# A change to a kernel

A Trainium2 kernel in Tile. Each change is traced through the code before it is run; then its result is given, and at the end why.

## The inputs

From the reference program:

~~~python
D_MODEL = 1024
BATCH = 1
SEQ = 256
DEPTH = 2
GRID_W = 64
CTX_LEN = 256
N_EVEN = (DEPTH + 1) // 2
N_ODD = DEPTH // 2
N_MOD = 6
EPS = 1e-6
FOURIER_HEADS = 4
FOURIER_HEAD_DIM = D_MODEL // 8
FOURIER_WIDTH = FOURIER_HEADS * FOURIER_HEAD_DIM
CONV_HEADS = 4
CONV_WIDTH = D_MODEL // 2
CONV_K = 3
EVEN_IN = FOURIER_WIDTH + 3 * CONV_WIDTH
EVEN_MIX = FOURIER_WIDTH + CONV_WIDTH
POOL_WINDOWS = (2, 4, 8, 16)
POOL_GROUPS = 4
POOL_GROUP_DIM = D_MODEL // 8
POOL_WIDTH = POOL_GROUPS * POOL_GROUP_DIM
HEAD_DIM = 64
N_Q_HEADS = (D_MODEL // 2) // HEAD_DIM
N_KV_HEADS = N_Q_HEADS // 4
Q_PER_KV = N_Q_HEADS // N_KV_HEADS
ATTN_WIDTH = N_Q_HEADS * HEAD_DIM
KV_WIDTH = N_KV_HEADS * HEAD_DIM
ODD_IN = POOL_WIDTH + ATTN_WIDTH + 2 * KV_WIDTH
ODD_MIX = POOL_WIDTH + ATTN_WIDTH
WINDOW = 128
BLOCK = 128
ROPE_THETA = 10000.0
N_EXPERTS = 16
N_GROUPS = 4
EXPERTS_PER_GROUP = N_EXPERTS // N_GROUPS
TOP_K = 2
D_EXPERT = D_MODEL // 2
_drawn_inputs = setup_inputs
def setup_inputs(seed: int = 0) -> dict:
    key = jax.random.key(seed)
    ks = jax.random.split(key, 24)
    f32 = jnp.float32
    nrm = lambda k, shape, s: jax.random.normal(k, shape, f32) * s
    D = D_MODEL
    return {
        "x": nrm(ks[0], (BATCH, SEQ, D), 1.0),
        "c": nrm(ks[1], (BATCH, D), 1.0),
        "ctx": nrm(ks[2], (BATCH, CTX_LEN, D), 1.0),
        "c_ctx": nrm(ks[3], (D,), 1.0),
        "ada_w": nrm(ks[4], (DEPTH, D, N_MOD * D), 0.5 * D ** -0.5),
        "ada_b": nrm(ks[5], (DEPTH, N_MOD * D), 0.02),
        "norm_mix_g": 1.0 + nrm(ks[6], (DEPTH, D), 0.02),
        "norm_ffn_g": 1.0 + nrm(ks[7], (DEPTH, D), 0.02),
        "even_w_in": nrm(ks[8], (N_EVEN, D, EVEN_IN), D ** -0.5),
        "even_conv_w": nrm(ks[9], (N_EVEN, CONV_K, CONV_WIDTH), CONV_K ** -0.5),
        "even_w_out": nrm(ks[10], (N_EVEN, EVEN_MIX, D), EVEN_MIX ** -0.5),
        "odd_w_in": nrm(ks[11], (N_ODD, D, ODD_IN), D ** -0.5),
        "odd_pool_w": nrm(ks[12], (N_ODD, POOL_GROUPS, POOL_GROUP_DIM, POOL_GROUP_DIM), POOL_GROUP_DIM ** -0.5),
        "odd_pool_scale": 1.0 + nrm(ks[13], (N_ODD, POOL_WIDTH), 0.02),
        "odd_sink": nrm(ks[14], (N_ODD, N_Q_HEADS), 0.5),
        "odd_w_out": nrm(ks[15], (N_ODD, ODD_MIX, D), ODD_MIX ** -0.5),
        "router_w": nrm(ks[16], (D, N_EXPERTS), D ** -0.5),
        "router_b": nrm(ks[17], (N_EXPERTS,), 0.01),
        "moe_w_gate": nrm(ks[18], (DEPTH, N_EXPERTS, D, D_EXPERT), D ** -0.5),
        "moe_w_up": nrm(ks[19], (DEPTH, N_EXPERTS, D, D_EXPERT), D ** -0.5),
        "moe_w_down": nrm(ks[20], (DEPTH, N_EXPERTS, D_EXPERT, D), D_EXPERT ** -0.5),
        "final_g": 1.0 + nrm(ks[21], (D,), 0.02),
    }
def setup_inputs(seed=0):
    import zlib
    import numpy as np
    out = dict(_drawn_inputs(seed))
    spreads = {}
    factors = {}
    for name, (base, spread) in spreads.items():
        noise = np.random.default_rng([zlib.crc32(name.encode()), seed]).standard_normal(out[name].shape)
        drawn = base * np.exp(spread * noise) if base else spread * noise
        out[name] = __import__('jax').numpy.asarray(drawn.astype(out[name].dtype))
    for name, factor in factors.items():
        out[name] = (out[name] * factor).astype(out[name].dtype)
    return out
~~~

## The kernel

This version passes the check below. Parts that the changes do not touch are left out, as marked.

~~~python
import math
from contextlib import ExitStack
import concourse.bass as bass
import concourse.tile as tile
from concourse import mybir
from concourse.bass import ds
from concourse._compat import with_exitstack
from concourse.masks import make_identity
F32 = mybir.dt.float32
F32R = mybir.dt.float32r
I32 = mybir.dt.int32
AF = mybir.ActivationFunctionType
OP = mybir.AluOpType
AX = mybir.AxisListType
D = 1024
KD = 8
NE = 16
EPS = 1e-6
NEG = -1.0e30
OFF = 4096.0
CAP0 = 128
CAP1 = 128
RING = 6
EXTRA = 3
NPIECE = 5
C_TRI, C_ONE, C_IOR, C_END = 0, 128, 256, 384
C_SEL, C_IOP, C_IDT, C_RK, C_THR, C_SEND = 0, 2, 3, 7, 11, 15
class Parts:
    def __init__(self, pieces, width):
        self.pieces, self.width = pieces, width
    def _at(self, j, k):
        w = self.width
        n = 1024 // w
        t = self.pieces[k // n][j]
        return t[:, (k % n) * w:(k % n + 1) * w]
    def h(self, k):
        return self._at(0, k)
    def l(self, k):
        return self._at(1, k)
class Stream:
    def __init__(self, tc, ring, nring, npiece):
        self.nc, self.ring = tc.nc, ring
        self.nring, self.npiece = nring, npiece
        self.src, self.key, self.split = [], [], []
        self.tiles, self.parts = {}, {}
        self.queue = []
        self.loaded = self.taken = 0
        self.made = self.freed = 0
        self.free = [(ring, nring)] * nring
        self.owner = {}
    def add(self, key, parts, split):
        i = len(self.key)
        self.key.append(key)
        self.src.append(parts)
        self.split.append(split)
        if split:
            self.queue += [(i, 0), (i, 1)]
    def load(self, n=1 << 30):
        while n and self.free and self.loaded < len(self.src):
            i, n = self.loaded, n - 1
            pool, bufs = self.owner[i] = self.free.pop(0)
            t = pool.tile([128, 4, 512], F32, name="w", tag="w", bufs=bufs)
            for dst, src in self.src[i]:
                self.nc.sync.dma_start(dst(t), src)
            self.tiles[i] = t
            self.loaded += 1
    def more(self, pool, n):
        self.free += [(pool, n)] * n
        self.load()
    def _release(self, i):
        self.tiles.pop(i)
        self.free.append(self.owner.pop(i))
        self.load()
    def _prep(self, upto=None):
        while self.made < len(self.queue) and self.made - self.freed < self.npiece:
# ... lines 76 to 79 left out
            hi = self.ring.tile([128, 1024], F32R, name="whi", tag="whi", bufs=self.npiece)
            lo = self.ring.tile([128, 1024], F32R, name="wlo", tag="wlo", bufs=self.npiece)
# ... lines 82 to 86 left out
            if j == 1:
                self._release(i)
    def take(self, key, width=512):
        i = self.taken
        assert self.key[i] == key, (self.key[i], key)
        self.taken += 1
        if self.split[i]:
            self._prep()
            assert len(self.parts[i]) == 2, (key, self.made, self.freed)
            return Parts(self.parts[i], width)
        return self.tiles[i]
    def half(self):
        self.freed += 1
        self._prep()
    def done(self):
        i = self.taken - 1
        if self.split[i]:
            self.parts.pop(i)
            self.freed += 1
            self._prep()
        else:
            self._release(i)
            self._prep()
@with_exitstack
def backbone(ctx: ExitStack, tc: tile.TileContext, I, out, dbg=None):
    nc = tc.nc
    dbg = dbg or {}
    V, S, G, T, Q = nc.vector, nc.scalar, nc.gpsimd, nc.tensor, nc.sync
    cp = ctx.enter_context(tc.tile_pool(name="cp", bufs=1))
    ring = ctx.enter_context(tc.tile_pool(name="ring", bufs=1))
    sm = ctx.enter_context(tc.tile_pool(name="sm", bufs=2))
    rs = ctx.enter_context(tc.tile_pool(name="rs", bufs=1))
    psum = ctx.enter_context(tc.tile_pool(name="psum", bufs=1, space=bass.MemoryType.PSUM))
    dram = ctx.enter_context(tc.tile_pool(name="dram", bufs=1, space=bass.MemoryType.DRAM))
    def phase(name):
        return tc.tile_pool(name=name, bufs=1, reuse_waits="tile")
    def mm_t():
        return psum.tile([128, 512], F32, name="mm", tag="mm", bufs=4)
    def y_t():
        return psum.tile([128, 512], F32, name="yp", tag="yp", bufs=2)
    def tr_t():
        return psum.tile([128, 512], F32, name="tr", tag="tr", bufs=2)
    def dump(name, ap):
        if name in dbg:
            nc.sync.dma_start(dbg[name], ap)
    st = Stream(tc, ring, RING, NPIECE)
    def add_sq(key, w, r0, c0, split=True):
        st.add(key, [(lambda t: t, w[r0:r0 + 512, c0:c0 + 512].rearrange("(k p) f -> p k f", p=128))], split)
    def add_ada(l, i, half):
        for s in range(2):
            add_sq(("ada", l, i, half), I["ada_w"][l], s * 512, i * D + half * 512, False)
    def add_cols(key, w, c0):
        for s in range(2):
            add_sq(key, w, s * 512, c0)
    ewi, ewo = I["even_w_in"][0], I["even_w_out"][0]
    owi, owo = I["odd_w_in"][0], I["odd_w_out"][0]
    EV = [(0, 0), (1, 1024), (2, 1536), (3, 512)]
    ADA_EVEN = [(0, i, h) for i in (2, 3, 4, 5) for h in range(2)] + [(1, 1, 0)]
    ADA_ROUTE = [(1, 1, 1), (1, 0, 0), (1, 0, 1)]
    ADA_ODD = [(1, i, h) for i in (3, 4, 2) for h in range(2)]
    ADA_ROUTE1 = [(1, 5, 0), (1, 5, 1)]
    for half in range(2):
# ... lines 149 to 156 left out
    for half in range(2):
# ... lines 158 to 163 left out
    def add_moe(l):
        wg, wu, wd = I["moe_w_gate"][l], I["moe_w_up"][l], I["moe_w_down"][l]
        def dn(e):
            for half in range(2):
                add_sq(("d", l, e), wd[e], 0, half * 512)
        for e in range(NE):
            add_cols(("g", l, e), wg[e], 0)
            if e:
                dn(e - 1)
            add_cols(("u", l, e), wu[e], 0)
        dn(NE - 1)
# ... lines 175 to 181 left out
    for half in range(2):
        add_sq(("oo", half), owo, 0, half * 512)
    for half in range(2):
        v = owo[512:1024, half * 512:half * 512 + 512].rearrange("(j c d) n -> j d c n", j=2, c=4)
        st.add(("ooa", half), [((lambda t, j=j: t[j * 64:(j + 1) * 64]), v[j]) for j in range(2)], True)
    for p in ADA_ROUTE1:
        add_ada(*p)
    add_moe(1)
    idt = cp.tile([128, 128], F32, name="idt")
    make_identity(nc, idt)
    small = ExitStack()
    vp = small.enter_context(phase("vp"))
    vc = vp.tile([16, 128], F32, name="vc")
    S.dma_start(vc[0:8], I["c"].rearrange("b (k p) -> (b k) p", p=128))
    S.dma_start(vc[8:16], I["c_ctx"].rearrange("(k p) -> k p", p=128))
    csm = cp.tile([128, C_SEND], F32, name="csm")
    S.dma_start(csm, I["k_small"])
    v1 = vp.tile([128, 128], F32, name="v1")
    S.dma_start(v1[0:96], I["ada_b"].rearrange("l (k p) -> (l k) p", p=128))
# ... lines 201 to 204 left out
    H = [cp.tile([128, D], F32, name=f"H{c}", tag=f"H{c // 2}", bufs=2) for c in range(4)]
# ... lines 206 to 209 left out
    cst = cp.tile([128, C_END], F32, name="cst")
    rw = cp.tile([128, KD, NE], F32, name="rw")
    rb = cp.tile([128, NE], F32, name="rb")
    snk = cp.tile([128, 8], F32, name="snk")
    def late_loads():
        G.dma_start(cst, I["k_cst"])
        G.dma_start(rw, I["router_w"].rearrange("(k p) e -> p k e", p=128))
        G.dma_start(rb, I["router_b"].partition_broadcast(128))
        G.dma_start(snk, I["odd_sink"][0].partition_broadcast(128))
    tri = cst[:, C_TRI:C_TRI + 128]
    one = cst[:, C_ONE:C_ONE + 128]
    ior = cst[:, C_IOR:C_IOR + 128]
    sel2 = csm[:, C_SEL:C_SEL + 2]
    iop = csm[:, C_IOP:C_IOP + 1]
    idk = csm[:, C_IDT:C_IDT + 4]
    rk4 = csm[:, C_RK:C_RK + 4]
    thr = csm[:, C_THR:C_THR + 4]
    c1 = cp.tile([128, 128], F32, name="c1")
    c2 = cp.tile([128, 16], F32, name="c2")
    sT = cp.tile([128, KD, 32], F32, name="sT")
    V.memset(sT, 0.0)
    ps = tr_t()
    T.transpose(ps[:, 0:16], vc, idt[0:16, 0:16])
    for j in range(2):
        S.activation(sT[:, :, j], ps[:, 8 * j:8 * j + 8], AF.Silu)
    ps = tr_t()
    T.transpose(ps[:, 0:128], v1, idt)
    V.tensor_copy(c1, ps[:, 0:128])
    idr = cp.tile([128, 128], F32R, name="idr")
    V.tensor_copy(idr, idt)
    small.close()
    mcol = [cp.tile([128, 48, 2], F32, name=f"mcol{l}") for l in range(2)]
    mrow = [dram.tile([2, 48, 128], F32, name=f"mrow{l}") for l in range(2)]
    pend = []
    def flush():
        while pend:
            pend.pop(0)()
    def ada(l, i, half):
        pa = y_t()
        for s in range(2):
            t = st.take(("ada", l, i, half))
            for j in range(4):
                T.matmul(pa[32 * j:32 * j + 32, :], sT[:, s * 4 + j, :], t[:, j, :],
                         start=(s == 0), stop=(s == 1), skip_group_check=True)
            st.done()
        part = sm.tile([128, 512], F32, name="part", tag="part", bufs=2)
        S.activation(part, pa, AF.Copy)
        flush()
        def fin():
            pc = tr_t()
            for q in range(4):
                T.matmul(pc[:, 2 * q:2 * q + 2], part[:, q * 128:(q + 1) * 128], sel2, start=True, stop=True)
            k0 = i * 8 + half * 4
            m = mcol[l][:, k0:k0 + 4, :]
            V.tensor_add(m, pc[:, 0:8].rearrange("p (k c) -> p k c", c=2),
                         c1[:, 48 * l + k0:48 * l + k0 + 4, None].to_broadcast([128, 4, 2]))
            if i in (1, 4):
                gc = c1[:, 96 + 8 * l:104 + 8 * l] if i == 1 else c2[:, 8 * l:8 * l + 8]
                V.scalar_tensor_tensor(m, m, 1.0, gc[:, half * 4:half * 4 + 4, None].to_broadcast([128, 4, 2]),
                                       op0=OP.add, op1=OP.mult)
        pend.append(fin)
    def rows(l, i0, i1, ns):
        n = (i1 - i0) * 8
        for s in range(ns):
            pt = tr_t()
            T.transpose(pt[0:n, 0:128], mcol[l][:, i0 * 8:i1 * 8, s], idt)
            rt = sm.tile([32, 128], F32, name="rowt", tag="rowt", bufs=1)
            S.copy(rt[0:n], pt[0:n, 0:128])
            Q.dma_start(mrow[l][s, i0 * 8:i1 * 8], rt[0:n])
    def spread(dst, l, i, s):
        Q.dma_start(dst, mrow[l][s, i * 8:i * 8 + 8].rearrange("k d -> (k d)").partition_broadcast(128))
    def rstd_of(h, junk):
        ss = sm.tile([128, 1], F32, name="ss", tag="ss", bufs=4)
        S.activation(junk, h, AF.Square, accum_out=ss)
        V.tensor_scalar(ss, ss, 1.0 / D, EPS, op0=OP.mult, op1=OP.add)
        S.activation(ss, ss, AF.Sqrt)
        r = sm.tile([128, 1], F32, name="rs", tag="rs", bufs=6)
        V.reciprocal(r, ss)
        return r
    def mm3(o, lh, ll, rh, rl, first, last):
        T.matmul(o, lh, rh, start=first, stop=False)
        T.matmul(o, lh, rl, start=False, stop=False)
        T.matmul(o, ll, rh, start=False, stop=last)
    def split(hi, lo, x, eng):
        S.activation(hi, x, AF.Copy)
        eng.tensor_sub(lo, x, hi.bitcast(F32))
    def add_mod(t, acc, pp, m, eng):
        V.tensor_mul(t, pp, m)
        eng.tensor_add(acc, acc, t)
    def route(nch, raw, r, bias):
        def t3(n, name):
            return rs.tile([128, nch, n], F32, name=name, tag=name)
# ... lines 302 to 310 left out
        a5 = rs.tile([128, n4, 5], F32, name="a5", tag="a5")
        G.memset(a5, 0.0)
        b2 = rs.tile([128, n4, 2], F32, name="b2", tag="b2")
        b1 = rs.tile([128, n4, 1], F32, name="b1", tag="b1")
        w4 = rs.tile([128, n4, 4], F32, name="w4", tag="w4")
# ... lines 316 to 324 left out
        pr = rs.tile([128, n4, 6], F32, name="pr", tag="pr")
# ... lines 326 to 330 left out
        mx = rs.tile([128, nch], F32, name="gmx", tag="gmx")
        V.tensor_reduce(mx, gs, axis=AX.X, op=OP.max)
# ... lines 333 to 336 left out
        V.tensor_reduce(mx, og, axis=AX.X, op=OP.max)
# ... lines 338 to 343 left out
        ws = rs.tile([128, nch], F32, name="ws", tag="ws")
        V.tensor_reduce(ws, comb, axis=AX.X, op=OP.add)
# ... lines 346 to 348 left out
    def positions(nch, oh, n):
        pp = tr_t()
        o2 = oh.rearrange("p c n -> p (c n)")
        T.matmul(pp[:, 0:nch * n], tri, o2, start=True, stop=False)
        for c in range(1, nch):
            T.matmul(pp[:, c * n:nch * n], one, o2[:, 0:(nch - c) * n], start=False, stop=(c == nch - 1))
        pm = rs.tile([128, nch, n], F32, name="posm", tag="posm")
        V.scalar_tensor_tensor(pm.rearrange("p c n -> p (c n)"), pp[:, 0:nch * n], 1.0, o2, op0=OP.add, op1=OP.mult)
        return pm
    def router_setup(l, pool, ns):
        rws = pool.tile([128, ns, KD, NE], F32, name="rws", tag="rws")
        lgb = pool.tile([128, ns, NE], F32, name="lgb", tag="lgb")
        pb = tr_t()
        for s in range(ns):
            V.tensor_mul(rws[:, s], rw, mcol[l][:, 32:40, s:s + 1].to_broadcast([128, KD, NE]))
            for k in range(KD):
                T.matmul(pb[:, s * 16:s * 16 + 16], mcol[l][:, 24 + k, s:s + 1].to_broadcast([128, 128]), rw[:, k],
                         start=(k == 0), stop=(k == KD - 1))
        V.tensor_copy(lgb, pb[:, 0:ns * 16].rearrange("p (s e) -> p s e", s=ns))
        return rws, lgb
    def raw_logits(h, hT, o, w):
        for hf in range(2):
            pt = tr_t()
            for q in range(4):
                k = hf * 4 + q
                T.transpose(pt[:, q * 128:(q + 1) * 128], h[:, k * 128:(k + 1) * 128], idt)
            S.copy(hT[:, hf * 4:hf * 4 + 4].rearrange("p k t -> p (k t)"), pt)
        for k in range(KD):
            T.matmul(o, hT[:, k], w[:, k], start=(k == 0), stop=(k == KD - 1))
    fd = dram.tile([512, D], F32, name="fd")
    with phase("even") as ep:
        def big(name, tag, dt=F32):
            return ep.tile([128, KD, 512], dt, name=name, tag=tag)
        def t2k(name):
            return ep.tile([128, 512], F32, name=name, tag="t2k", bufs=4)
        def t4k(name, tag, bufs=2):
            return ep.tile([128, D], F32, name=name, tag=tag, bufs=bufs)
        cn = ep.tile([128, 2, 2, 256], F32, name="cn", tag="cn")
        dft = ep.tile([128, 256], F32, name="dft")
        vf = ep.tile([16, 128], F32, name="vf")
# ... lines 389 to 395 left out
        def norm_T(ks):
            for k in ks:
                pt = tr_t()
                for c in range(4):
                    T.transpose(pt[:, c * 128:(c + 1) * 128], xs[c][:, k * 128:(k + 1) * 128], idt)
                a = t2k("aT")
                for s in range(2):
                    V.tensor_scalar(a[:, s * 256:(s + 1) * 256], pt[:, s * 256:(s + 1) * 256],
                                    mcol[0][:, 8 + k, s:s + 1], mcol[0][:, k, s:s + 1], op0=OP.mult, op1=OP.add)
                split(aTh[:, k], aTl[:, k], a, V if k % 2 else G)
        fillers = []
        def fill(n):
            for _ in range(n):
                if fillers:
                    fillers.pop(0)()
        def ei_slot(b, s, banks):
            w = st.take(("ei", b))
            for k in range(4):
                kk = s * 4 + k
                for ch in range(4):
                    cs = slice(ch * 128, ch * 128 + 128)
                    mm3(banks[ch], w.h(k)[:, cs], w.l(k)[:, cs], aTh[:, kk], aTl[:, kk], kk == 0, kk == 7)
                if k == 1:
                    st.half()
                fill(1)
            st.done()
        banks = [mm_t() for _ in range(4)]
        for half in range(2):
# ... lines 424 to 436 left out
        Ps = [ep.tile([128, 4, 256], F32, name=f"P{h}", tag="P", bufs=2) for h in range(4)]
        def four1(h):
            def f():
                for i in range(2):
                    pp = tr_t()
                    for j in range(2):
                        c = i * 2 + j
                        T.matmul(pp[:, j * 256:(j + 1) * 256], ufs[h][:, c * 128:(c + 1) * 128], dft,
                                 start=True, stop=True)
                    S.copy(Ps[h][:, i * 2:i * 2 + 2].rearrange("p c f -> p (c f)"), pp)
            return f
        def four2(h):
            def f():
                pp = tr_t()
                for s in range(2):
                    for n in range(4):
                        j, q = divmod(n, 2)
                        T.matmul(pp[:, s * 256:(s + 1) * 256], Ps[h][:, 2 * s + j, q * 128:(q + 1) * 128],
                                 cn[:, q, j], start=(n == 0), stop=(n == 3))
                V.tensor_copy(mixT[:, h], pp)
            return f
# ... lines 458 to 460 left out
        zs = [ep.tile([128, 2, 2, 258], F32, name=f"z{j}", tag="z", bufs=2) for j in range(2)]
# ... lines 462 to 468 left out
        for b, _ in EV[1:]:
# ... lines 470 to 504 left out
        for half in range(2):
            banks = [mm_t() for _ in range(4)]
            hs = slice(half * 512, half * 512 + 512)
            for s in range(2):
                w = st.take(("eo", half))
# ... lines 510 to 512 left out
                for k, c in order:
                    kk = s * 4 + k
                    cs = slice(c * 128, c * 128 + 128)
                    mm3(banks[c], mTh[:, kk, cs], mTl[:, kk, cs], w.h(k), w.l(k), kk == 0, kk == 7)
                    if s == 1 and k == 3:
                        add_mod(t2k("am"), H[c][:, hs], banks[c], m2b[c // 2][:, hs], V if half else G)
                    if s == 0 and (k, c) == (1, 3):
                        st.half()
                if s == 1:
# ... lines 522 to 528 left out
        for c in range(4):
            s = c // 2
            r = rstd_of(H[c], t4k("junk2", "cn", 1))
            r0.append(r)
            raw_logits(H[c], ep.tile([128, KD, 128], F32, name="hT", tag="hT", bufs=2), lg[:, c * 16:c * 16 + 16], rws[:, s])
            f = t4k("f", "z")
            V.scalar_tensor_tensor(f, H[c], r, s4b[:, s * D:(s + 1) * D], op0=OP.mult, op1=OP.mult)
            (G if c % 2 else V).tensor_add(f, f, s4b[:, (2 + s) * D:(3 + s) * D])
            Q.dma_start(fd[c * 128:(c + 1) * 128], f)
        oh, og, comb = route(4, lg, r0, [lgb[:, c // 2] for c in range(4)])
        pm = positions(4, oh, 16)
        dump("f0", fd)
        dump("comb0", comb)
    def gu(key, xh, xl):
        pp = mm_t()
        for s in range(2):
            w = st.take(key)
            for k in range(4):
                kk = s * 4 + k
                mm3(pp, xh[:, kk], xl[:, kk], w.h(k), w.l(k), kk == 0, kk == 7)
                if k == 1:
                    st.half()
            st.done()
        return pp
    def hidden(pool, pg, pu, w):
        sg = pool.tile([128, 512], F32, name="sg", tag="sg", bufs=2)
        S.activation(sg, pg, AF.Silu)
        V.scalar_tensor_tensor(sg, sg, w, pu, op0=OP.mult, op1=OP.mult)
        return sg
    def hid_T(pool, hid):
        pt = tr_t()
        for q in range(4):
            T.transpose(pt[:, q * 128:(q + 1) * 128], hid[:, q * 128:(q + 1) * 128], idt)
        hh = pool.tile([128, 4, 128], F32R, name="hh", tag="hh", bufs=1)
        hl = pool.tile([128, 4, 128], F32R, name="hl", tag="hl", bufs=1)
        p4 = pt.rearrange("p (k t) -> p k t", k=4)
        S.activation(hh, p4, AF.Copy)
        V.tensor_sub(hl, p4, hh.bitcast(F32))
        return hh, hl
    def overflow(l, pool, nch, pm, n, comb, cap, m5, chunk, nb):
        mx = pool.tile([128, 1], F32, name="ovm", tag="ovm")
        V.tensor_reduce(mx, pm.rearrange("p c n -> p (c n)"), axis=AX.X, op=OP.max)
        pt = tr_t()
        T.transpose(pt[0:1, 0:128], mx, idt)
        m1 = pool.tile([1, 1], F32, name="ovs", tag="ovs")
        V.tensor_reduce(m1, pt[0:1, 0:128], axis=AX.X, op=OP.max)
        mi = pool.tile([1, 1], I32, name="ovi", tag="ovi")
        V.tensor_copy(mi, m1)
        reg = nc.values_load(mi[0:1, 0:1], min_val=0, max_val=512)
        def body():
            cov = pool.tile([128, nch, 16], F32, name="cov", tag="cov")
            if n == 16:
                V.scalar_tensor_tensor(cov, pm, float(cap), comb, op0=OP.is_gt, op1=OP.mult)
            else:
                V.scalar_tensor_tensor(cov.rearrange("p c (g e) -> p (c g) e", e=4),
                                       pm.rearrange("p c g -> p (c g)")[:, :, None].to_broadcast([128, nch * 4, 4]),
                                       float(cap), comb.rearrange("p c (g e) -> p (c g) e", e=4),
                                       op0=OP.is_gt, op1=OP.mult)
            for c in range(nch):
                f = pool.tile([128, D], F32, name="ov_f", tag="yh", bufs=nb)
                chunk(c, f)
                fT = pool.tile([128, KD, 128], F32, name="ov_fT", tag="yh", bufs=nb)
                for hf in range(2):
                    pt = tr_t()
                    for q in range(4):
                        k = hf * 4 + q
                        T.transpose(pt[:, q * 128:(q + 1) * 128], f[:, k * 128:(k + 1) * 128], idt)
                    V.tensor_copy(fT[:, hf * 4:hf * 4 + 4].rearrange("p k t -> p (k t)"), pt)
                with tc.For_i(0, NE, 1) as e:
                    pg, pu = mm_t(), mm_t()
                    for k in range(KD):
                        w = pool.tile([128, 2, 512], F32, name="ov_w", tag="yl", bufs=nb)
                        for j, wn in enumerate(("moe_w_gate", "moe_w_up")):
                            S.dma_start(w[:, j], I[wn][l, ds(e, 1), k * 128:(k + 1) * 128, :].rearrange("a p f -> (a p) f"))
                        T.matmul(pg, fT[:, k], w[:, 0], start=(k == 0), stop=(k == KD - 1))
                        T.matmul(pu, fT[:, k], w[:, 1], start=(k == 0), stop=(k == KD - 1))
                    sg = pool.tile([128, 512], F32, name="ov_sg", tag="sg", bufs=2)
                    S.activation(sg, pg, AF.Silu)
                    V.tensor_mul(sg, sg, pu)
                    hT = pool.tile([128, 512], F32, name="ov_hT", tag="sg", bufs=2)
                    pt = tr_t()
                    for q in range(4):
                        T.transpose(pt[:, q * 128:(q + 1) * 128], sg[:, q * 128:(q + 1) * 128], idt)
                    V.tensor_copy(hT, pt)
                    py = [y_t(), y_t()]
                    for q in range(4):
                        w = pool.tile([128, D], F32, name="ov_wd", tag="yl", bufs=nb)
                        S.dma_start(w, I["moe_w_down"][l, ds(e, 1), q * 128:(q + 1) * 128, :].rearrange("a p f -> (a p) f"))
                        for hf in range(2):
                            T.matmul(py[hf], hT[:, q * 128:(q + 1) * 128], w[:, hf * 512:(hf + 1) * 512],
                                     start=(q == 0), stop=(q == 3))
                    for hf in range(2):
                        hs = slice(hf * 512, hf * 512 + 512)
                        t = pool.tile([128, 512], F32, name="ov_t", tag="amt", bufs=2)
                        V.scalar_tensor_tensor(t, py[hf], cov[:, c, ds(e, 1)], m5(c)[:, hs], op0=OP.mult, op1=OP.mult)
                        V.tensor_add(H[c][:, hs], H[c][:, hs], t)
        with tc.If(reg > cap):
            body()
    with phase("moe0") as mp:
        xg = [mp.tile([128, D], F32, name=f"xg{j}") for j in range(2)]
        for t in xg:
            G.memset(t, 0.0)
        idw = mp.tile([128, 4, 16, 4], F32R, name="idw")
        for j in (0, 3):
            V.tensor_copy(idw[:, :, :, j], idk[:, :, None].to_broadcast([128, 4, 16]))
        V.tensor_copy(idw[:, :, :, 1], comb)
        V.tensor_sub(idw[:, :, :, 2], comb, idw[:, :, :, 1].bitcast(F32))
        slw = mp.tile([128, 16], F32, name="slw")
        sli = mp.tile([128, 16], I32, name="sli")
        def slots(e):
            se = mp.tile([128, 4, 128], F32R, name="se", tag="se", bufs=1)
            for c in range(4):
                V.tensor_scalar(se[:, c], ior, pm[:, c, e:e + 1], None, op0=OP.is_equal)
            pp = tr_t()
            for c in range(4):
                T.matmul(pp[:, 0:4], se[:, c], idw[:, c, e], start=(c == 0), stop=(c == 3))
            V.tensor_scalar(sli[:, e:e + 1], pp[:, 0:1], OFF, None, op0=OP.add)
            V.tensor_reduce(slw[:, e:e + 1], pp[:, 1:3], axis=AX.X, op=OP.add)
        def gather(e):
            G.indirect_dma_start(out=xg[e % 2], out_offset=None, in_=fd,
                                 in_offset=bass.IndirectOffsetOnAxis(ap=sli[:, e:e + 1], axis=0),
                                 bounds_check=511, oob_is_err=False)
        xT = {}
        def xpose(e):
            xh = mp.tile([128, KD, 128], F32R, name="xh", tag="xh", bufs=2)
            xl = mp.tile([128, KD, 128], F32R, name="xl", tag="xl", bufs=2)
            for hf in range(2):
                pt = tr_t()
                for q in range(4):
                    k = hf * 4 + q
                    T.transpose(pt[:, q * 128:(q + 1) * 128], xg[e % 2][:, k * 128:(k + 1) * 128], idt)
                fs = slice(hf * 4, hf * 4 + 4)
                split(xh[:, fs], xl[:, fs], pt.rearrange("p (k t) -> p k t", k=4), V)
            xT[e] = (xh, xl)
        slots(0)
        gather(0)
        slots(1)
        gather(1)
        pt = tr_t()
        for c in range(4):
            T.transpose(pt[0:16, c * 128:(c + 1) * 128], pm[:, c], idt)
        pmT = mp.tile([16, 512], F32R, name="pmT")
        V.tensor_copy(pmT, pt[0:16, :])
# ... lines 672 to 675 left out
        m5b = mp.tile([128, 2, D], F32, name="m5b")
        for s in range(2):
            spread(m5b[:, s], 0, 5, s)
        seT = {}
        def slotsT(e):
            pb = tr_t()
            T.matmul(pb, idr[0:16, e:e + 1].to_broadcast([16, 128]), pmT, start=True, stop=True)
            t = mp.tile([128, 512], F32R, name="seT", tag="seT", bufs=4)
            V.tensor_scalar(t, pb, iop, None, op0=OP.is_equal)
            seT[e] = t
        ys = {}
        def down(e, hh, hl):
            yh = mp.tile([128, D], F32R, name="yh", tag="yh", bufs=4)
            yl = mp.tile([128, D], F32R, name="yl", tag="yl", bufs=4)
            for half in range(2):
                hs = slice(half * 512, half * 512 + 512)
                w = st.take(("d", 0, e))
                pp = y_t()
                for k in range(4):
                    mm3(pp, hh[:, k], hl[:, k], w.h(k), w.l(k), k == 0, k == 3)
                    if k == 1:
                        st.half()
                st.done()
                split(yh[:, hs], yl[:, hs], pp, V)
            ys[e] = (yh, yl)
        def combine(g):
            for c in range(4):
                for half in range(2):
                    hs = slice(half * 512, half * 512 + 512)
                    pp = mm_t()
                    n = 0
                    for e in range(4 * g, 4 * g + 4):
                        for t in ys[e]:
                            T.matmul(pp, seT[e][:, c * 128:(c + 1) * 128], t[:, hs], start=(n == 0), stop=(n == 7))
                            n += 1
                    am = mp.tile([128, 512], F32, name="am", tag="amt", bufs=2)
                    add_mod(am, H[c][:, hs], pp, m5b[:, c // 2, hs], V if g == 3 else G)
        overflow(0, mp, 4, pm, 16, comb, CAP0, lambda c: m5b[:, c // 2],
                 lambda c, t: S.dma_start(t, fd[c * 128:(c + 1) * 128]), 4)
        xpose(0)
        slots(2)
        gather(2)
        pg = gu(("g", 0, 0), *xT[0])
        pend_c = []
        for e in range(NE):
            if e:
                hh, hl = hid_T(mp, hid)
                down(e - 1, hh, hl)
                if e % 4 == 0:
                    pend_c.append(e // 4 - 1)
            pu = gu(("u", 0, e), *xT.pop(e))
            hid = hidden(mp, pg, pu, slw[:, e:e + 1])
            if e + 1 < NE:
                xpose(e + 1)
                if e + 3 < NE:
                    slots(e + 3)
                    gather(e + 3)
            if pend_c:
                combine(pend_c.pop(0))
            slotsT(e)
            if e + 1 < NE:
                pg = gu(("g", 0, e + 1), *xT[e + 1])
        hh, hl = hid_T(mp, hid)
        down(NE - 1, hh, hl)
        combine(3)
        for c in range(4):
            dump(f"h_l0_{c}", H[c])
    fp = ctx.enter_context(phase("fp"))
    fl = fp.tile([128, 2, D], F32R, name="fl")
    with phase("odd") as op:
        def t4k(name):
            return op.tile([128, D], F32, name=name, tag="X", bufs=4)
        def a4k(name, dt=F32):
            return op.tile([128, D], dt, name=name, tag="A", bufs=8)
        def t2k(name):
            return op.tile([128, 512], F32, name=name, tag="t2k", bufs=3)
        band = op.tile([128, 2, 4, 256], F32, name="band")
        G.dma_start(band, I["k_band"])
        rope = op.tile([128, 2, 2, 64], F32, name="rope")
        G.dma_start(rope, I["k_rope"])
        mask = op.tile([128, 2, 128], F32, name="mask")
        G.dma_start(mask, I["k_mask"])
        pw = op.tile([128, 4, 128], F32, name="pw")
        G.dma_start(pw, I["odd_pool_w"][0].rearrange("g c d -> c g d"))
        aT = []
        for c in range(4):
            s = c // 2
            x = t4k(f"x{c}")
            r = rstd_of(H[c], x)
            V.tensor_scalar(x, H[c], r, None, op0=OP.mult)
            ah, al = (a4k(f"a{p}{c}", F32R).rearrange("p (k t) -> p k t", k=KD) for p in "hl")
            for hf in range(2):
                pt = tr_t()
                for q in range(4):
                    k = hf * 4 + q
                    T.transpose(pt[:, q * 128:(q + 1) * 128], x[:, k * 128:(k + 1) * 128], idt)
                a = t2k("aT").rearrange("p (k t) -> p k t", k=4)
                fs = slice(hf * 4, hf * 4 + 4)
                V.tensor_mul(a, pt.rearrange("p (k t) -> p k t", k=4),
                             mcol[1][:, 8 + hf * 4:12 + hf * 4, s:s + 1].to_broadcast([128, 4, 128]))
                V.tensor_add(a, a, mcol[1][:, hf * 4:hf * 4 + 4, s:s + 1].to_broadcast([128, 4, 128]))
                split(ah[:, fs], al[:, fs], a, G if hf else V)
            aT.append((ah, al))
        def rope_to(dst, pp, c, nh):
            n = nh * 64
            t1, t2 = t2k("t1"), t2k("t2")
            V.tensor_mul(t1[:, :n].rearrange("p (h d) -> p h d", d=64), pp.rearrange("p (h d) -> p h d", d=64),
                         rope[:, c, 0][:, None, :].to_broadcast([128, nh, 64]))
            pv = pp.rearrange("p (h r i) -> p h r i", r=2, i=16)
            tv = t2[:, :n].rearrange("p (h r i) -> p h r i", r=2, i=16)
# ... lines 786 to 790 left out
            G.tensor_add(dst, t1[:, :n], t2[:, :n])
        def lat_block(key):
            banks = [mm_t(), mm_t()]
            for s in range(2):
                w = st.take(key)
                for k in range(4):
                    kk = s * 4 + k
                    for c in range(2):
                        mm3(banks[c], aT[c][0][:, kk], aT[c][1][:, kk], w.h(k), w.l(k), kk == 0, kk == 7)
                    if k == 1:
                        st.half()
                st.done()
            return banks
# ... lines 804 to 808 left out
        kr = op.tile([128, 4, 128], F32, name="kr")
        vv = op.tile([128, 4, 128], F32, name="vv")
# ... lines 811 to 830 left out
        pt = tr_t()
        for c in range(4):
            T.transpose(pt[:, c * 128:(c + 1) * 128], kr[:, c], idt)
        kT = op.tile([128, 512], F32, name="kT")
        S.copy(kT, pt)
        bp = lat_block(("op",))
        U = t4k("U").rearrange("p (c f) -> p c f", c=2)
# ... lines 838 to 840 left out
        def pool_group(g):
            pp = tr_t()
            for j in range(2):
                T.matmul(pp[:, 0:256], U[:, j, g * 128:(g + 1) * 128], band[:, j, g], start=(j == 0), stop=(j == 1))
            t = op.tile([128, 256], F32, name="pT", tag="pT", bufs=2)
            S.copy(t, pp[:, 0:256])
            def f():
                p2 = tr_t()
                T.matmul(p2[:, 0:256], pw[:, g], t, start=True, stop=True)
                V.tensor_scalar(t, p2[:, 0:256], c1[:, 124 + g:125 + g], None, op0=OP.mult)
                split(mT[0][0][:, g], mT[0][1][:, g], t, G)
            return f
        sc = 0.125
        PN = {}
        def scores(b, c):
            mx = op.tile([128, 2], F32, name="mx", tag="mx", bufs=3)
# ... lines 857 to 867 left out
            nm = op.tile([128, 2], F32, name="nm", tag="nm", bufs=3)
            V.scalar_tensor_tensor(nm, mx, sc, sk, op0=OP.mult, op1=OP.max)
            V.tensor_scalar(nm, nm, -1.0, None, op0=OP.mult)
            den = op.tile([128, 2], F32, name="den", tag="den", bufs=3)
            es = op.tile([128, 2], F32, name="es", tag="es", bufs=3)
# ... lines 873 to 883 left out
        def attend(b, c):
# ... lines 885 to 887 left out
            for v in range(2):
# ... lines 889 to 891 left out
                pT = op.tile([128, 4, 128], F32, name="pTT", tag="pTT", bufs=2)
# ... lines 893 to 922 left out
        for j, key in enumerate(("oo", "ooa")):
# ... lines 924 to 940 left out
        for c in range(2):
# ... lines 942 to 949 left out
            fh.append(cp.tile([128, D], F32R, name=f"fh{c}", tag="H1", bufs=2))
# ... lines 951 to 956 left out
        pm = positions(2, og, 4)
        dump("comb1", comb)
    with phase("moe1") as mp:
        st.more(mp, EXTRA)
        m5b = mp.tile([128, D], F32, name="m5b1")
        spread(m5b, 1, 5, 0)
        gfb = mp.tile([128, D], F32, name="gfb")
        Q.dma_start(gfb, I["final_g"].partition_broadcast(128))
        pt = tr_t()
        for c in range(2):
            T.transpose(pt[0:4, c * 128:(c + 1) * 128], pm[:, c], idt)
        pmT = mp.tile([4, 256], F32R, name="pmT1")
        V.tensor_copy(pmT, pt[0:4, 0:256])
        xT, slw, sgT = {}, {}, {}
        def gather1(g):
            sg = mp.tile([128, 2, 128], F32R, name="sgm", tag="sgm", bufs=2)
            for c in range(2):
                V.tensor_scalar(sg[:, c], ior, pm[:, c, g:g + 1], None, op0=OP.is_equal)
            xh = mp.tile([128, KD, 128], F32R, name="xh1", tag="xh", bufs=2)
            xl = mp.tile([128, KD, 128], F32R, name="xl1", tag="xl", bufs=2)
# ... lines 977 to 991 left out
            w = mp.tile([128, 4], F32, name="slw1", tag="slw1", bufs=2)
# ... lines 993 to 996 left out
            t = mp.tile([128, 256], F32R, name="sgT", tag="sgT", bufs=2)
            V.tensor_scalar(t, pb[:, 0:256], iop, None, op0=OP.is_equal)
            sgT[g] = t
        yp = {}
        def down1(e, hh, hl):
# ... lines 1002 to 1011 left out
            if j == 3:
                yh = mp.tile([128, D], F32R, name="yh1", tag="yh", bufs=2)
                yl = mp.tile([128, D], F32R, name="yl1", tag="yl", bufs=2)
# ... lines 1015 to 1018 left out
        def combine1(g):
            for c in range(2):
                for half in range(2):
                    hs = slice(half * 512, half * 512 + 512)
                    pp = mm_t()
                    for n, t in enumerate(yp[g]):
                        T.matmul(pp, sgT[g][:, c * 128:(c + 1) * 128], t[:, hs], start=(n == 0), stop=(n == 1))
                    am = mp.tile([128, 512], F32, name="am", tag="amt", bufs=2)
                    add_mod(am, H[c][:, hs], pp, m5b[:, hs], V if g == 3 else G)
        gather1(0)
        overflow(1, mp, 2, pm, 4, comb, CAP1, lambda c: m5b,
                 lambda c, t: V.tensor_add(t, fh[c].bitcast(F32), fl[:, c].bitcast(F32)), 2)
        pg = gu(("g", 1, 0), *xT[0])
        pend_c = []
        for e in range(NE):
            g, j = divmod(e, 4)
            if e:
                hh, hl = hid_T(mp, hid)
                down1(e - 1, hh, hl)
                if j == 0:
                    pend_c.append(g - 1)
            pu = gu(("u", 1, e), *xT[g])
            hid = hidden(mp, pg, pu, slw[g][:, j:j + 1])
            if j == 3 and g < 3:
                gather1(g + 1)
            if pend_c:
                combine1(pend_c.pop(0))
            if e + 1 < NE:
                pg = gu(("g", 1, e + 1), *xT[(e + 1) // 4])
        hh, hl = hid_T(mp, hid)
        down1(NE - 1, hh, hl)
        combine1(3)
        for c in range(2):
            o = mp.tile([128, D], F32, name="o", tag="xh", bufs=2)
            r = rstd_of(H[c], o)
            V.scalar_tensor_tensor(o, H[c], r, gfb, op0=OP.mult, op1=OP.mult)
            Q.dma_start(out[0, c * 128:(c + 1) * 128], o)
def constants():
    import numpy as np
    f = np.float32
    p = np.arange(128)
    cst = np.zeros((128, C_END), f)
    cst[:, C_TRI:C_TRI + 128] = p[:, None] < p[None, :]
    cst[:, C_ONE:C_ONE + 128] = 1
    cst[:, C_IOR:C_IOR + 128] = p[None, :] + 1
    small = np.zeros((128, C_SEND), f)
    for c in range(2):
        small[:, C_SEL + c] = p % 32 == c
    small[:, C_IOP] = p + 1
    for c in range(4):
        small[:, C_IDT + c] = p + 128 * c - OFF
    small[:, C_RK:C_RK + 4] = 4 - np.arange(4)
    small[:, C_THR:C_THR + 4] = 2 - np.arange(4)
    ang = 2 * np.pi * (np.outer(p, p) % 128) / 128
    dftd = np.concatenate([np.cos(ang), np.sin(ang)], 1) / math.sqrt(128)
    mask = np.stack([np.where(p[None, :] <= p[:, None], 0, NEG), np.where(p[:, None] <= p[None, :], 0, NEG)], 1)
    n = np.arange(256)
    an = 2 * np.pi * (np.outer(n, n) % 256) / 256
    k_dft = np.stack([np.cos(an) / 16, -np.sin(an) / 16], 0).reshape(2, 2, 128, 256).transpose(2, 0, 1, 3)
    band = np.zeros((256, 4, 256))
    for g, w in enumerate((2, 4, 8, 16)):
        for t in range(256):
            a, b = max(0, t - w // 2), min(256, t + w // 2 + 1)
            band[a:b, g, t] = 1.0 / (b - a)
            band[t, g, t] -= 1.0
    band = band.reshape(2, 128, 4, 256).transpose(1, 0, 2, 3)
    inv = f(10000.0) ** (-np.arange(16, dtype=f) / f(16))
    pos = np.stack([n // 64, n % 64], 1).astype(f)
    a = (pos[:, :, None] * inv).astype(f).astype(np.float64)
    rope = np.zeros((256, 2, 2, 2, 16))
    rope[:, 0] = np.cos(a)[:, :, None, :]
    rope[:, 1, :, 0] = -np.sin(a)
    rope[:, 1, :, 1] = np.sin(a)
    rope = rope.reshape(2, 128, 2, 64).transpose(1, 0, 2, 3)
    out = {"k_cst": cst, "k_small": small, "k_dftd": dftd, "k_dft": k_dft, "k_mask": mask, "k_band": band,
           "k_rope": rope}
    return {k: np.ascontiguousarray(v.astype(f)) for k, v in out.items()}
_INS = ["x", "c", "ctx", "c_ctx", "ada_w", "ada_b", "norm_mix_g", "norm_ffn_g", "even_w_in", "even_conv_w",
        "even_w_out", "odd_w_in", "odd_pool_w", "odd_pool_scale", "odd_sink", "odd_w_out", "router_w", "router_b",
        "moe_w_gate", "moe_w_up", "moe_w_down", "final_g"]
_OUTS = [((1, 256, 1024), "float32")]
def kernel(**inputs):
    import numpy as _np
    import concourse.bacc as _bacc
    import concourse.tile as _tile
    from concourse import mybir as _mybir
    from concourse.bass_utils import run_bass_kernel_spmd as _run
    nc = _bacc.Bacc("TRN2", target_bir_lowering=False, num_devices=1)
    given = {name: _np.ascontiguousarray(inputs[name]) for name in _INS}
    given.update(constants())
    arrays, args = {}, {}
    for name, a in given.items():
        arrays[f"in_{name}_dram"] = a
        args[name] = nc.dram_tensor(f"in_{name}_dram", a.shape, _mybir.dt.from_np(a.dtype), kind="ExternalInput").ap()
    outs = []
    for i, (shape, dtype) in enumerate(_OUTS):
        dt = _mybir.dt.from_np(_np.dtype(dtype))
        outs.append(nc.dram_tensor(f"out_{i}_dram", shape, dt, kind="ExternalOutput").ap())
    with _tile.TileContext(nc) as tc:
        backbone(tc, args, outs[0])
    r = _run(nc, [arrays], core_ids=[0])
    return r.results[0]["out_0_dram"]
~~~

## The check

Each version is built for the chip and then run in the instruction-level simulator with its race detector on. The run must end, and the outputs must be finite and agree with the reference within bounds. A version can fail by a data race, a semaphore race, a deadlock, NaN or inf, wrong values, a read of memory that it has not written, or a refusal by the build. The simulator fills memory that was never written with NaN and refuses most reads of bytes that still belong to an earlier tile. Tile gives a tile its slot at its first write; tiles of one tag take their slots in the order in which the code first writes them, while other ready work may be reordered; a deadlock over slots is found when the kernel is built. The race detector takes semaphore waits and drains, with what follows from them, as order. Queue order serves between TensorE's matmuls and transposes, except in the row-tile case below; on another engine it does not order a compute instruction's write after an earlier compute instruction's read, whatever the distance. It also counts as data races, when nothing orders them, two engines on one PSUM bank and 32-partition quadrant, reads included; two matmuls from different row tiles of one tiling mode into one bank and quadrant; and two Pool instructions in which different Q7 cores both read or both write the same 16 partitions, the cores being counted from each operand's start partition. A wait on an engine's compute instruction covers its earlier compute instructions. Most reads of SBUF or PSUM bytes last written under another tensor's name are refused, padding included.

## Change 1, to the kernel above

~~~diff
--- before.py
+++ after.py
@@ -19,12 +19,13 @@
 NEG = -1.0e30
 OFF = 4096.0
 CAP0 = 128
+NDG = 2
 CAP1 = 128
 RING = 6
 EXTRA = 3
 NPIECE = 5
 C_TRI, C_ONE, C_IOR, C_END = 0, 128, 256, 384
-C_SEL, C_IOP, C_IDT, C_RK, C_THR, C_SEND = 0, 2, 3, 7, 11, 15
+C_SEL, C_IOP, C_IDT, C_RK, C_THR, C_ROW, C_SEND = 0, 2, 3, 7, 11, 15, 31
 class Parts:
     def __init__(self, pieces, width):
         self.pieces, self.width = pieces, width
@@ -224,6 +225,7 @@
     idk = csm[:, C_IDT:C_IDT + 4]
     rk4 = csm[:, C_RK:C_RK + 4]
     thr = csm[:, C_THR:C_THR + 4]
+    row0 = csm[:, C_ROW:C_ROW + 16]
     c1 = cp.tile([128, 128], F32, name="c1")
     c2 = cp.tile([128, 16], F32, name="c2")
     sT = cp.tile([128, KD, 32], F32, name="sT")
@@ -539,7 +541,7 @@
         pm = positions(4, oh, 16)
         dump("f0", fd)
         dump("comb0", comb)
-    def gu(key, xh, xl):
+    def gu(key, xh, xl, at={}):
         pp = mm_t()
         for s in range(2):
             w = st.take(key)
@@ -548,6 +550,9 @@
                 mm3(pp, xh[:, kk], xl[:, kk], w.h(k), w.l(k), kk == 0, kk == 7)
                 if k == 1:
                     st.half()
+                if k % 2:
+                    for f in at.get(kk // 2, ()):
+                        f()
             st.done()
         return pp
     def hidden(pool, pg, pu, w):
@@ -633,6 +638,21 @@
             V.tensor_copy(idw[:, :, :, j], idk[:, :, None].to_broadcast([128, 4, 16]))
         V.tensor_copy(idw[:, :, :, 1], comb)
         V.tensor_sub(idw[:, :, :, 2], comb, idw[:, :, :, 1].bitcast(F32))
+        ng = 4 * NDG
+        vr, vt = (mp.tile([128, 4, ng], F32, name=n) for n in ("vr", "vt"))
+        v2 = mp.tile([128, 2, 4], F32, name="v2")
+        v3 = mp.tile([128, 2, 4], F32, name="v3")
+        ix = mp.tile([128, 2, 4], I32, name="ix")
+        def rows_of():
+            V.scalar_tensor_tensor(vr, pm[:, :, 0:ng], float(CAP0), pm[:, :, 0:ng], op0=OP.is_le, op1=OP.mult)
+            V.tensor_add(vt, vr, row0[:, None, 0:ng].to_broadcast([128, 4, ng]))
+            V.scalar_tensor_tensor(vr, vr, 0.5, vt, op0=OP.is_ge, op1=OP.mult)
+            V.tensor_reduce(v2[:, 0], vr, axis=AX.X, op=OP.max)
+            V.tensor_reduce(v2[:, 1], vr, axis=AX.X, op=OP.add)
+            V.tensor_sub(v2[:, 1], v2[:, 1], v2[:, 0])
+            V.tensor_scalar(v3, v2, 0.5, 1e6, op0=OP.is_lt, op1=OP.mult)
+            V.scalar_tensor_tensor(ix, v2, -1.0, v3, op0=OP.add, op1=OP.add)
+        yd = dram.tile([ng * 128, D], F32, name="yd")
         slw = mp.tile([128, 16], F32, name="slw")
         sli = mp.tile([128, 16], I32, name="sli")
         def slots(e):
@@ -649,17 +669,16 @@
                                  in_offset=bass.IndirectOffsetOnAxis(ap=sli[:, e:e + 1], axis=0),
                                  bounds_check=511, oob_is_err=False)
         xT = {}
-        def xpose(e):
-            xh = mp.tile([128, KD, 128], F32R, name="xh", tag="xh", bufs=2)
-            xl = mp.tile([128, KD, 128], F32R, name="xl", tag="xl", bufs=2)
-            for hf in range(2):
-                pt = tr_t()
-                for q in range(4):
-                    k = hf * 4 + q
-                    T.transpose(pt[:, q * 128:(q + 1) * 128], xg[e % 2][:, k * 128:(k + 1) * 128], idt)
-                fs = slice(hf * 4, hf * 4 + 4)
-                split(xh[:, fs], xl[:, fs], pt.rearrange("p (k t) -> p k t", k=4), V)
-            xT[e] = (xh, xl)
+        def xpose(e, hf):
+            if hf == 0:
+                xT[e] = tuple(mp.tile([128, KD, 128], F32R, name=n, tag=n, bufs=2) for n in ("xh", "xl"))
+            xh, xl = xT[e]
+            pt = tr_t()
+            for q in range(4):
+                k = hf * 4 + q
+                T.transpose(pt[:, q * 128:(q + 1) * 128], xg[e % 2][:, k * 128:(k + 1) * 128], idt)
+            fs = slice(hf * 4, hf * 4 + 4)
+            split(xh[:, fs], xl[:, fs], pt.rearrange("p (k t) -> p k t", k=4), V)
         slots(0)
         gather(0)
         slots(1)
@@ -685,8 +704,10 @@
             seT[e] = t
         ys = {}
         def down(e, hh, hl):
-            yh = mp.tile([128, D], F32R, name="yh", tag="yh", bufs=4)
-            yl = mp.tile([128, D], F32R, name="yl", tag="yl", bufs=4)
+            dg = e < ng
+            yh = mp.tile([128, D], F32 if dg else F32R, name="yh", tag="yh", bufs=4)
+            if not dg:
+                yl = mp.tile([128, D], F32R, name="yl", tag="yl", bufs=4)
             for half in range(2):
                 hs = slice(half * 512, half * 512 + 512)
                 w = st.take(("d", 0, e))
@@ -696,48 +717,82 @@
                     if k == 1:
                         st.half()
                 st.done()
-                split(yh[:, hs], yl[:, hs], pp, V)
-            ys[e] = (yh, yl)
-        def combine(g):
+                if dg:
+                    (V.tensor_copy if half else S.copy)(yh[:, hs], pp)
+                else:
+                    split(yh[:, hs], yl[:, hs], pp, V)
+            if dg:
+                Q.dma_start(yd[e * 128:(e + 1) * 128], yh)
+            else:
+                ys[e] = (yh, yl)
+        def fetch(c):
+            t = [mp.tile([128, D], F32, name="yg", tag="yl", bufs=4) for _ in range(2)]
+            for j in range(2):
+                G.memset(t[j], 0.0)
+                G.indirect_dma_start(out=t[j], out_offset=None, in_=yd,
+                                     in_offset=bass.IndirectOffsetOnAxis(ap=ix[:, j, c:c + 1], axis=0),
+                                     bounds_check=ng * 128 - 1, oob_is_err=False)
+            V.tensor_add(t[0], t[0], t[1])
+            V.tensor_mul(t[0], t[0], m5b[:, c // 2])
+            V.tensor_add(H[c], H[c], t[0])
+        def combine_unit(es, c, half):
+            hs = slice(half * 512, half * 512 + 512)
+            pp = mm_t()
+            n = 0
+            for e in es:
+                for t in ys[e]:
+                    T.matmul(pp, seT[e][:, c * 128:(c + 1) * 128], t[:, hs], start=(n == 0),
+                             stop=(n == 2 * len(es) - 1))
+                    n += 1
+            am = mp.tile([128, 512], F32, name="am", tag="amt", bufs=2)
+            add_mod(am, H[c][:, hs], pp, m5b[:, c // 2, hs], V if es[-1] == NE - 1 else G)
+        work = []
+        def more(n):
+            for _ in range(n):
+                if work:
+                    work.pop(0)()
+        def combine(es):
             for c in range(4):
                 for half in range(2):
-                    hs = slice(half * 512, half * 512 + 512)
-                    pp = mm_t()
-                    n = 0
-                    for e in range(4 * g, 4 * g + 4):
-                        for t in ys[e]:
-                            T.matmul(pp, seT[e][:, c * 128:(c + 1) * 128], t[:, hs], start=(n == 0), stop=(n == 7))
-                            n += 1
-                    am = mp.tile([128, 512], F32, name="am", tag="amt", bufs=2)
-                    add_mod(am, H[c][:, hs], pp, m5b[:, c // 2, hs], V if g == 3 else G)
+                    work.append(lambda c=c, half=half: combine_unit(es, c, half))
         overflow(0, mp, 4, pm, 16, comb, CAP0, lambda c: m5b[:, c // 2],
                  lambda c, t: S.dma_start(t, fd[c * 128:(c + 1) * 128]), 4)
-        xpose(0)
+        xpose(0, 0)
+        xpose(0, 1)
         slots(2)
         gather(2)
+        rows_of()
+        hT = {}
+        def hidT(e, hid):
+            hT[e] = hid_T(mp, hid)
         pg = gu(("g", 0, 0), *xT[0])
-        pend_c = []
         for e in range(NE):
             if e:
-                hh, hl = hid_T(mp, hid)
-                down(e - 1, hh, hl)
-                if e % 4 == 0:
-                    pend_c.append(e // 4 - 1)
-            pu = gu(("u", 0, e), *xT.pop(e))
+                down(e - 1, *hT.pop(e - 1))
+            if e > ng and e % 4 == 0:
+                combine(range(e - 4, e))
+            at = {}
+            if e + 1 < NE:
+                at[0] = [lambda: xpose(e + 1, 0)]
+                at[2] = [lambda: xpose(e + 1, 1)]
+            if e >= ng:
+                at[1] = [lambda: slotsT(e)]
+            if e + 3 < NE:
+                at[3] = [lambda: (slots(e + 3), gather(e + 3))]
+            pu = gu(("u", 0, e), *xT.pop(e), at)
             hid = hidden(mp, pg, pu, slw[:, e:e + 1])
+            if ng <= e < ng + 4:
+                fetch(e - ng)
+            if e == NE - 1:
+                combine(range(NE - 4, NE - 1))
+            more(8)
             if e + 1 < NE:
-                xpose(e + 1)
-                if e + 3 < NE:
-                    slots(e + 3)
-                    gather(e + 3)
-            if pend_c:
-                combine(pend_c.pop(0))
-            slotsT(e)
-            if e + 1 < NE:
-                pg = gu(("g", 0, e + 1), *xT[e + 1])
-        hh, hl = hid_T(mp, hid)
-        down(NE - 1, hh, hl)
-        combine(3)
+                pg = gu(("g", 0, e + 1), *xT[e + 1], {2: [lambda: hidT(e, hid)]})
+            else:
+                hidT(e, hid)
+        down(NE - 1, *hT.pop(NE - 1))
+        combine([NE - 1])
+        more(8)
         for c in range(4):
             dump(f"h_l0_{c}", H[c])
     fp = ctx.enter_context(phase("fp"))
@@ -1069,6 +1124,7 @@
         small[:, C_IDT + c] = p + 128 * c - OFF
     small[:, C_RK:C_RK + 4] = 4 - np.arange(4)
     small[:, C_THR:C_THR + 4] = 2 - np.arange(4)
+    small[:, C_ROW:C_ROW + 16] = 128 * np.arange(16)
     ang = 2 * np.pi * (np.outer(p, p) % 128) / 128
     dftd = np.concatenate([np.cos(ang), np.sin(ang)], 1) / math.sqrt(128)
     mask = np.stack([np.where(p[None, :] <= p[:, None], 0, NEG), np.where(p[:, None] <= p[None, :], 0, NEG)], 1)
~~~

### Trace

1. Hunks in order.
- Constants: `NDG = 2`, so `ng = 8`; `csm` widens to 31 columns, `C_ROW = 15`, view `row0`.
- `gu`: hooks `at[kk // 2]` run at odd `k`.
- moe0 setup: new tiles `vr`, `vt` [128,4,8], `v2`, `v3`, `ix` [128,2,4], `rows_of`, DRAM tile `yd` [1024,1024].
- `xpose` is cut into halves (tags xh, xl, tr).
- `down`: for e < 8 an F32 tile of tag yh, copied from the yp bank, then a DMA to `yd`.
- `fetch`: two tiles of tag yl (bufs 4), memset, gather, three VectorE operations into `H[c]`.
- `combine` becomes queued units (tags mm, amt, seT).
- Main loop reordered; `hid_T` moves into the next gate `gu`.
- `constants`: row bases `128 * arange(16)`.

2. Constants. Columns 15..30 fill up to `C_SEND = 31`. `S.dma_start(csm, I["k_small"])` writes the whole tile, and `row0[:, None, 0:ng]` reads columns 15..22. Closed.

3. Indices in `rows_of`. `pm` is the exclusive count plus 1, times the one-hot, so a chosen expert holds a 1-based position. `vr` keeps positions ≤ 128 and then becomes position + 128e where position ≥ 1, else 0. `ix = v2 - 1 + v3`. With e = 3 and position 5 the row is 384 + 5 − 1 = 388. `se` matches `ior = p + 1`, so slot 4 holds position 5 and `down` stores it at `yd[384 + 4]`; the two agree. With two chosen experts, max gives one row and sum minus max gives the other. With none, v2 = 0 and ix = 999999, above `bounds_check` 1023, so the row keeps the zero of `G.memset(t[j], 0.0)`. The largest valid index is 896 + 128 − 1 = 1023. All values lie below 2^24. `route` is partly left out; two experts per token follows `TOP_K = 2`. Writers precede readers: `vr`, `vt`, `v2[:, 0]`, `v2[:, 1]`, `v3`, `ix`.

4. Hooks. `k % 2` fires at kk = 1, 3, 5, 7, giving keys 0, 1, 2, 3. The lambdas run within the trip that makes them, so `e` is current. `hidT(e, hid)` fires at kk = 5 of gate e+1, and `hT.pop(e)` follows in trip e+1.

5. Does `xg` get overwritten early? Before the loop: gathers 0 and 1, `xpose(0, ·)`, then `gather(2)` into `xg[0]`. Trip 0: `xpose(1,0)`, `xpose(1,1)` read `xg[1]`, then key 3 runs `gather(3)` into `xg[1]`. Trip 1 reads `xg[0]`, which holds expert 2. The last gather is 15 at e = 12 into `xg[1]`, read at e = 14. Every read precedes the refill in code, and Tile draws the waits from that order.

6. Tags xh, xl (bufs 2). `xT[e+1]` is first written at kk = 1 of up e, taking the slot of `xT[e-1]`, last read by up e−1. Only e and e+1 are live.

7. PSUM. Tag mm (4): `pg`, `pu` are both released by `hidden` before `more(8)` allocates; each unit's tile is read at once by `add_mod`. Tag tr (2): each hook's tile is consumed inside the hook. Tags hh, hl (bufs 1): `hid_T(e)` follows `down(e-1)`, which read the earlier pair at the start of trip e. In `down`, `S.copy` and `V.tensor_copy` read different `y_t()` tiles, hence different banks; both engines may read PSUM.

8. Tag yh (4 slots). Tiles 0..7 are freed once the DMA to `yd` has read them. `yh8..yh11` are written in trips 9..12 and read by the units run at `more(8)` of trip 12. `yh12` comes in trip 13. `yh12..14` are read in trip 15, `yh15` after the loop. At most four are live.

9. Tag seT (4 slots). Can `slotsT(12)` get a slot? `slotsT(e)` runs for e ≥ 8 as key 1 inside `gu(("u", 0, e), ...)`. Trips 8, 9, 10, 11 write `seT[8..11]`, filling all four slots. Their only readers are the matmuls in `combine_unit`. In trip 12, `combine(range(8, 12))` merely appends to `work`; the units are emitted at `more(8)`, after the up `gu`, after `hidden`. Yet `at[1] = [lambda: slotsT(e)]` allocates a fifth seT tile at kk = 3 of that `gu`. The passing code ran `combine(...)` before `slotsT(e)`; the new code has them the other way round. The write `V.tensor_scalar(t, pb, iop, ...)` must wait until all eight units have read `seT[8]`.

10. Is that a cycle, given that ready work may be reordered? Follow what the units need.
- seT[8..11] and ys[8..11]: all written earlier; `yl11` is checked in step 11.
- mm slots: `pg(12)` and `pu(12)` hold two of four and were first written before the unit tiles, so the tag order is met. Two slots remain for the units, each freed by `V.tensor_mul(t, pp, m)`.
- amt slots (2): freed by `G.tensor_add(acc, acc, t)` on `H[c]`, which follows `fetch(c)` of trips 8..11.
None of these depends on seT[12] by data. The stalled write holds `pb`, one tr slot; the other tr slot still serves `xpose(13,1)` and `slots(15)` one after the other, and the units use no tr tile. The next seT write, `slotsT(13)`, queues behind in tag order and would hold the second tr slot, but the units do not wait on it. Since the slot is given at the first write and other ready work may be moved ahead, the eight units can be scheduled before the write of seT[12]. The wait delays; it closes no cycle. `seT[12..14]`, read in trip 15, and `seT[15]`, read afterwards, take slots freed by the same units.

11. Tag yl (4 slots), shared with `yg`. Order of first writes: trip 8 yg, yg; trip 9 `yl8`, yg, yg; trip 10 `yl9`, yg, yg; trip 11 `yl10`, then yg, yg. Live long-term at trip 9: one, plus two yg = 3. Trip 10: two plus two = 4. Trip 11: `yl8`, `yl9`, `yl10` are held until the units of trip 12, so one slot is free. `fetch(3)` needs two at once: `t[0]` takes the last slot, and `G.memset(t[1], 0.0)` needs a fifth.

12. Who frees a slot? `t[0]` is released only after `V.tensor_add(t[0], t[0], t[1])`, which needs `t[1]`. `yl8..10` are released after all units of `combine(range(8, 12))`, each of which also reads `ys[11]`, including `yl11`. `yl11` is first written in `down(11)` in trip 12, after `t[1]` in the code, so in tag order it waits behind `t[1]` and needs a slot too. The unit for c = 3 also adds into `H[3]` after `fetch(3)`. So `t[1]` waits for a slot, the slot waits for the units, and the units wait for `yl11`, which waits for `t[1]`. Reordering cannot break this cycle.

13. Remaining places. `yd` rows 0..1023 are written by `down(0..7)`; `down(7)` opens trip 8, ahead of `fetch(0)`. The DMA from an F32 `yh` to F32 `yd` has no cast, so it is legal on the sync queue. Coverage is complete: experts 0..7 by `fetch`, 8..11, 12..14 and 15 by units. SBUF growth is about 0.4 KiB per partition; the total cannot be formed. `_prep` is partly left out; the order of `st.take` keys (up e, gate e+1, down e) is unchanged.

14. Weighing. The seT inversion is at most a stall. The yl shortage in `fetch(3)` is certain on every schedule, and a deadlock over slots is found when the kernel is built, before any race or value could show. The forecast is a deadlock.

Verdict before the run: it deadlocks (chance of passing: 4 in 100).

### Result

The version deadlocked.

~~~text
DeadlockException: Deadlock detected!
Tile yg_4474 (needed by I-4479, InstMemset from kernel.py::731) is waiting for a slot of tag 'yl' of pool 'moe0' (bufs=4); all of that tag's slots are held by yg_4473, yl_3935, yl_4137, yl_4339.
Tile seT_4622 (needed by I-4623, InstTensorScalarPtr from kernel.py::703) is waiting for a slot of tag 'seT' (without tag= or offset=, a tile's tag is its name) of pool 'moe0' (bufs=4); all of that tag's slots are held by seT_3814, seT_4016, seT_4218, seT_4420.
Tile whi_4778 (needed by I-4780, InstActivation from kernel.py::83) is waiting for a slot of tag 'whi' (without tag= or offset=, a tile's tag is its name) of pool 'ring' (bufs=5); all of that tag's slots are held by whi_4586, whi_4599, whi_4624, whi_4634, whi_4668.
Tile mm_4723 (needed by I-4724, InstMatmult from kernel.py::744) is waiting for a slot of tag 'mm' (without tag= or offset=, a tile's tag is its name) of pool 'psum' (bufs=4); all of that tag's slots are held by mm_4675, mm_4687, mm_4699, mm_4711.
Tile yp_4827 (needed by I-4828, InstMatmult from kernel.py::292) is waiting for a slot of tag 'yp' (without tag= or offset=, a tile's tag is its name) of pool 'psum' (bufs=2); all of that tag's slots are held by yp_4542, yp_4567.
Tile tr_4925 (needed by I-4926, InstMatmult from kernel.py::679) is waiting for a slot of tag 'tr' (without tag= or offset=, a tile's tag is its name) of pool 'psum' (bufs=2); all of that tag's slots are held by tr_4620, tr_4905.
Tile w_4782 (needed by I-4783, InstDMACopy from kernel.py::65) is waiting for a slot of tag 'w' (without tag= or offset=, a tile's tag is its name) of pool 'ring' (bufs=6); all of that tag's slots are held by w_4497, w_4519, w_4553, w_4578, w_4603, w_4638.
If the tiles on a line above must be live at the same time, raise bufs= for their tag or give some of them another tag.
  line 1173, in kernel: with _tile.TileContext(nc) as tc:
~~~

## Trying a fix

Step 12 found this: yg_4474 is `t[1]` of `fetch(3)`, and yg_4473 its `t[0]`; yl_3935, yl_4137 and yl_4339 are experts 8 to 10. The repair must fetch before those three accumulate; two fetches per trip need no extra memory.

~~~diff
--- before.py
+++ after.py
@@ -782,6 +782,7 @@
             pu = gu(("u", 0, e), *xT.pop(e), at)
             hid = hidden(mp, pg, pu, slw[:, e:e + 1])
-            if ng <= e < ng + 4:
-                fetch(e - ng)
+            if ng <= e < ng + 2:
+                fetch(2 * (e - ng))
+                fetch(2 * (e - ng) + 1)
             if e == NE - 1:
                 combine(range(NE - 4, NE - 1))
~~~

Trip 8 needs at most four yl slots; trip 9 has only `yl8` held, so `fetch(2)` gets its pair, and its release serves `fetch(3)`. Afterwards `yl8` to `yl11` fill four slots without yg. The seT wait should clear once the units run: their mm tiles were already granted past it. A race hidden behind the deadlock remains possible, but nothing printed points to one. Chance of passing: 82 in 100.

The patched version passed the check.

The run confirms the two-per-trip fetch and, for this input, the index path, and it shows that the seT order of step 10 alone is no deadlock; the patched version was not run on a chip. The patch cures the fault. It gives up spreading the gathers over trips 8 to 11. "must fetch before those three accumulate" is too strong: two tiles taken one after the other would also need only one free slot. `slotsT(12)` could be moved after the units of experts 8 to 11, which free its slot.

## Why change 1 failed

The rule comes from the code and the message: tiles of one tag share `bufs` slots, and a slot returns only after the tile's last access, read or write. Before the change, in the main loop only `down` took the yl tag there, one group of experts needs exactly four, and `combine` freed the group before the next one's tiles were needed.

On a chip. The build stops while the instructions are being ordered, so no program exists and nothing reaches a chip.

On a chip. The build stops while the instructions are being ordered, so no program exists and nothing reaches a chip.

The trace in hindsight. Steps 11 and 12 decided it. Step 10 judged the seT order a stall, and the patched version, which keeps that order, passes. Step 10 errs over `yl11`: "all written earlier" is true of it only in the order of the code, since it could not be written in the failing version, so the eight units could not finish there as step 10 says. It is step 12, not step 11, that checks `yl11`. Step 3 rested on the left-out `route` for two experts per token; the patched version runs that index path and its values agree within bounds.

To carry over. When a new temporary borrows an existing tag, count trip by trip the long-lived tiles of that tag plus the temporaries needed together, against `bufs`. If the count overflows, check whether the readers that free a slot need the waiting tile itself or one that comes after it in that tag's order.
